# A change to a kernel

A Trainium2 kernel in Tile. Each change is traced through the code before it is run; then its result is given, and at the end why.

## The inputs

From the reference program:

~~~python
D_MODEL = 1024
BATCH = 1
SEQ = 512
DEPTH = 1
POOL_WINDOWS = (2, 4, 8, 16)
POOL_GROUPS = len(POOL_WINDOWS)
POOL_WIDTH = D_MODEL
POOL_GROUP = POOL_WIDTH // POOL_GROUPS
SGU_CHUNK = 128
SGU_WIDTH = D_MODEL
SGU_HEADS = 8
SGU_HEAD_DIM = SGU_WIDTH // SGU_HEADS
N_BRANCHES = 2
IN_WIDTH = POOL_WIDTH + 2 * SGU_WIDTH + N_BRANCHES * D_MODEL
D_FF = 2816
CONV_WIDTH = 3
PLE_DIM = 256
EPS = 1e-6
DEPTH_2 = 2
N_MIXERS = 2
A_HEADS = 16
A_KV_HEADS = 2
A_HEAD_DIM = 64
WINDOW = 128
BLOCK = 128
NUM_BUCKETS = 32
MAX_DISTANCE = 128
B_HEADS = 16
Q_LORA = 256
KV_LORA = 128
QK_NOPE = 64
QK_ROPE = 32
V_DIM = 64
ROPE_BASE = 10000.0
NEG = -1e30
N_A_LAYERS = (DEPTH_2 + 1) // 2
N_B_LAYERS = DEPTH_2 // 2
A_IN_COLS = (A_HEADS + 2 * A_KV_HEADS) * A_HEAD_DIM
B_IN_COLS = Q_LORA + KV_LORA + QK_ROPE
_drawn_inputs = setup_inputs
def setup_inputs(seed=0):
    out = dict(first_inputs(seed))
    for name, value in second_inputs(seed + 1).items():
        if name != "x":
            out[name + "_2"] = value
    return out
def setup_inputs(seed=0):
    import zlib
    import numpy as np
    out = dict(_drawn_inputs(seed))
    spreads = {}
    factors = {'sgu_norm': 8.0,
     'b_spatial': 3.188,
     'conv_b': 3.411,
     'ple_norm': 6.614,
     'a_q_gain_2': 6.822,
     'a_k_gain_2': 6.367,
     'a_sinks_2': 3.137,
     'b_q_norm_2': 8.0,
     'b_kv_norm_2': 5.158,
     'b_q_gain_2': 8.0,
     'b_k_gain_2': 7.998}
    for name, (base, spread) in spreads.items():
        noise = np.random.default_rng([zlib.crc32(name.encode()), seed]).standard_normal(out[name].shape)
        drawn = base * np.exp(spread * noise) if base else spread * noise
        out[name] = __import__('jax').numpy.asarray(drawn.astype(out[name].dtype))
    for name, factor in factors.items():
        out[name] = (out[name] * factor).astype(out[name].dtype)
    return out
~~~

## The kernel

This version passes the check below. Parts that the changes do not touch are left out, as marked.

~~~python
from contextlib import ExitStack
import fractions
import math
import numpy as np
import concourse.bass as bass
import concourse.tile as tile
from concourse import mybir
F32 = mybir.dt.float32
F32R = mybir.dt.float32r
BF16 = mybir.dt.bfloat16
I32 = mybir.dt.int32
AF = mybir.ActivationFunctionType
ALU = mybir.AluOpType
AX = mybir.AxisListType
PSUM = bass.MemoryType.PSUM
DRAM = bass.MemoryType.DRAM
P = 128
S = 512
D = 1024
KD = D // P
DFF = 2816
KF = DFF // P
EPS = 1e-6
WINDOWS = (2, 4, 8, 16)
NEG = -1e30
CH = 1024
AHEAD = 3
FW = 528
INV_2PI = 159154943091895335768883763372514362034459645740456448747667344
TURN = []
for _ in range(5):
    _rest = fractions.Fraction(INV_2PI, 10 ** 63) - sum(map(fractions.Fraction, TURN))
    _unit = fractions.Fraction(2) ** (math.floor(math.log2(_rest)) - 10)
    TURN.append(float(_rest // _unit * _unit))
def _blocks(w, ks, c0, c1):
    return [w[k * P:(k + 1) * P, c0:c1] for k in ks]
def _cat(parts):
    return np.concatenate(parts, axis=1)
def pack_mixer(a):
    w = a["w_in"][0]
    out = []
    def proj(c0):
        out.append(_cat(_blocks(w, range(KD), c0, c0 + P)))
    def pool(g):
        wp = a["w_pool"][0][g]
        out.append(_cat([b for m in range(2) for b in _blocks(wp, range(2), m * P, (m + 1) * P)]))
# ... lines 47 to 57 stand in the diff
        for kk in range(4):
            out.append(_cat(_blocks(w, range(2 * kk, 2 * kk + 2), c0, c0 + 512)))
    for j in range(KD):
        proj(D + j * P)
    for j in range(KD):
        proj(4 * D + j * P)
        out.append(_cat(_blocks(a["w_branch_b"][0], range(KD), j * P, (j + 1) * P)))
    for j in range(KD):
        out.append(_cat(_blocks(a["w_out"][0], range(KD), j * P, (j + 1) * P)))
    return out
def pack_up_down(wa, wb, wd):
    out = []
    def pair(j):
# ... lines 71 to 79 left out
    for j in range(12, KF):
        pair(j)
# ... lines 82 to 86 left out
def pack_ple(a):
    out = []
    for j in range(KD):
        out.append(_cat(_blocks(a["w_ple"][0], range(2), j * P, (j + 1) * P)))
        out.append(_cat(_blocks(a["w_ple_gate"][0], range(KD), j * P, (j + 1) * P)))
    return out
def pack_ffn(which, i):
# ... lines 94 to 111 stand in the diff
    for m in range(3):
        out.append(_cat(_blocks(w, range(KD), m * P, (m + 1) * P)))
    out.append(_cat(_blocks(w, range(KD), 384, 416)))
# ... lines 115 to 123 stand in the diff
    return np.broadcast_to(v.reshape(1, -1), (P, v.size))
def pack_vecs(a):
    one = np.ones(32, np.float32)
    parts = {
        "mix": _cols(a["mix_norm"]),
        "psc": _cols(a["pool_scale"]),
# ... lines 130 to 179 left out
def pack_misc(a):
# ... lines 181 to 185 left out
    prev = np.concatenate([np.zeros((1, 16), np.float32), rb[:-1]])
# ... lines 187 to 198 left out
class Weights:
# ... lines 200 to 205 left out
    def _make(self):
        nc, i = self.nc, self.made
        n = self.sizes[i]
        raw = self.pool.tile([P, CH], F32, name="wr", tag="wr", bufs=3)[:, :n]
        h = self.pool.tile([P, CH], F32R, name="wh", tag="wh", bufs=AHEAD + 1)[:, :n]
        lo = self.pool.tile([P, CH], F32R, name="wl", tag="wl", bufs=AHEAD + 1)[:, :n]
        nc.sync.dma_start(out=raw, in_=self.flat[self.off:self.off + P * n].rearrange("(p n) -> p n", p=P))
        nc.scalar.copy(out=h, in_=raw)
# ... lines 214 to 217 left out
    def next(self, n):
        while self.made < len(self.sizes) and self.made <= self.used + AHEAD:
            self._make()
        assert self.sizes[self.used] == n, (self.used, self.sizes[self.used], n)
        r = self.ready.pop(self.used)
        self.used += 1
        return r
class Core:
    def __init__(self, ctx, tc, A, sizes, vo, co):
        self.tc, self.nc, self.A = tc, tc.nc, A
        nc = tc.nc
        ec = ctx.enter_context
        self.cp = ec(tc.tile_pool(name="c", bufs=1))
# ... lines 231 to 237 stand in the diff
        self.vo, self.co = vo, co
        self.vec = self.cp.tile([P, A["vec"].shape[1]], F32, name="vec")
        self.con = self.cp.tile([P, A["con"].shape[1]], F32, name="con")
        self.ones = self.cp.tile([P, P], F32, name="ones")
        self.mcol = self.cp.tile([P, 1], F32, name="mcol")
        self.x = [self.xp.tile([P, S], F32, name=f"x{j}") for j in range(KD)]
        self.W = Weights(nc, self.wp, A["w"], sizes)
        self.bg = []
# ... lines 246 to 256 left out
    def v(self, name, j=0, n=1):
        i = self.vo[name] + j
        return self.vec[:, i:i + n]
    def f(self, n=S):
        return self.fp.tile([P, FW], F32, name="f", tag="f")[:, :n]
    def op(self):
        t = self.opp.tile([P, 2, S], F32R, name="op", tag="op")
        return t[:, 0], t[:, 1]
    def opf(self):
        return self.opp.tile([P, 2 * S], F32, name="opf", tag="op")
    def ps(self):
        return self.pp.tile([P, S], F32, name="ps", tag="ps")
    def sm(self, tag, shape, dt=F32, bufs=None):
        return self.smp.tile([P] + shape, dt, name=tag, tag=tag, bufs=bufs)
    def scratch(self):
        t, at = self.opf(), [0]
# ... lines 273 to 277 left out
    def step(self, n=1):
        for _ in range(n):
            if self.bg:
                self.bg.pop(0)()
    def mm(self, ps, w, x, start, stop):
        te = self.nc.tensor
        te.matmul(ps, lhsT=w[0], rhs=x[0], start=start, stop=False)
        te.matmul(ps, lhsT=w[0], rhs=x[1], start=False, stop=False)
        te.matmul(ps, lhsT=w[1], rhs=x[0], start=False, stop=stop)
    def proj(self, ops, w, o=0, ps=None):
        ps = ps if ps is not None else self.ps()
        for k in range(len(ops)):
            self.mm(ps, self.wsl(w, o + k * P, P), ops[k], k == 0, k == len(ops) - 1)
        return ps
    def wsl(self, w, o, n):
        return w[0][:, o:o + n], w[1][:, o:o + n]
    def split(self, src, dst=None, scale=None):
        nc = self.nc
        h, lo = dst if dst is not None else self.op()
        if scale is None:
            nc.scalar.copy(out=h, in_=src)
            nc.vector.tensor_tensor(out=lo, in0=src, in1=h.bitcast(F32), op=ALU.subtract)
        else:
            nc.scalar.activation(out=h, in_=src, func=AF.Copy, scale=scale)
            nc.vector.scalar_tensor_tensor(out=lo, in0=src, scalar=scale, in1=h.bitcast(F32),
                                           op0=ALU.mult, op1=ALU.subtract)
        return h, lo
    def rsqrt(self, v, n, tag):
        nc = self.nc
        i = self.sm("rsi", [n], I32)
        y = self.sm(tag, [n])
        t = self.sm("rst", [n])
        nc.vector.tensor_scalar(out=i, in0=v.bitcast(I32), scalar1=1, scalar2=None, op0=ALU.logical_shift_right)
        nc.vector.tensor_scalar(out=y.bitcast(I32), in0=i, scalar1=-1.0, scalar2=float(0x5f3759df),
                                op0=ALU.mult, op1=ALU.add)
        for _ in range(3):
            nc.vector.tensor_tensor(out=t, in0=y, in1=y, op=ALU.mult)
            nc.vector.scalar_tensor_tensor(out=t, in0=t, scalar=-0.5, in1=v, op0=ALU.mult, op1=ALU.mult)
            nc.vector.scalar_tensor_tensor(out=y, in0=t, scalar=1.5, in1=y, op0=ALU.add, op1=ALU.mult)
        return y
    def sumsq(self, srcs):
        nc = self.nc
        acc = None
        for s in srcs:
            q = self.f()
            nc.scalar.activation(out=q, in_=s, func=AF.Square)
            if acc is None:
                acc = q
# ... lines 326 to 330 left out
        ps = self.ps()
# ... lines 332 to 344 left out
        ps = self.ps()
        nc.tensor.matmul(ps, lhsT=self.ones, rhs=dg, start=True, stop=True)
        o = self.f()
        nc.scalar.copy(out=o, in_=ps)
# ... lines 349 to 351 left out
    def mul(self, out, a, b):
        self.nc.vector.tensor_tensor(out=out, in0=a, in1=b, op=ALU.mult)
        return out
    def mixer(self):
        nc, W = self.nc, self.W
        xo = self.operands(self.v("mix", 0, KD))
        rt = self.rstd_tok()
# ... lines 359 to 366 left out
        def window(g, j):
            w = WINDOWS[g]
            ps = self.proj(xo, W.next(CH))
            z = self.f(FW)
            nc.vector.memset(z[:, 0:16], 0.0)
            self.mul(z[:, 16:], ps, rB)
            cur, sh = z, 1
            while sh < w:
                nx = self.f(FW)
                nc.vector.memset(nx[:, 0:16], 0.0)
                nc.gpsimd.tensor_tensor(out=nx[:, 16:], in0=cur[:, 16:], in1=cur[:, 16 - sh:FW - sh], op=ALU.add)
                cur, sh = nx, 2 * sh
            self.mul(cur[:, 16:16 + w - 1], cur[:, 16:16 + w - 1], self.c(f"rc{w}", w - 1))
            o = self.f()
            nc.vector.scalar_tensor_tensor(out=o, in0=cur[:, 16:], scalar=1.0 / w, in1=z[:, 16:],
                                           op0=ALU.mult, op1=ALU.subtract)
            return self.split(o)
        pooled, ya = {}, {}
        def pool(g):
            w = W.next(4 * P)
# ... lines 387 to 408 stand in the diff
            pss = [self.ps() for _ in range(4)]
            for kk in range(4):
                w = W.next(CH)
                for t in range(4):
                    for k2 in range(2):
                        k = 2 * kk + k2
                        self.mm(pss[t], (xo[k][0][:, t * P:(t + 1) * P], xo[k][1][:, t * P:(t + 1) * P]),
                                self.wsl(w, k2 * S, S), k == 0, k == KD - 1)
            for t in range(4):
                g = self.f()
                nc.scalar.activation(out=g, in_=pss[t], func=AF.Gelu, scale=rt[:, t:t + 1])
                vo[t][half] = self.split(g)
                q = self.f()
                nc.scalar.activation(out=q, in_=g, func=AF.Square, accum_out=ss[:, t, half:half + 1])
        sv = self.sm("vsv", [4])
# ... lines 424 to 441 left out
        prev = None
        for h in range(8):
# ... lines 444 to 450 left out
            prev = (h, u)
        s = gate()
        mix(*prev)
        mo = []
        for j in range(KD):
            ps = self.proj(gated, W.next(CH))
            self.mul(s, s, ps)
            nc.vector.tensor_tensor(out=s, in0=s, in1=tt[j], op=ALU.add)
            mo.append(self.split(s))
            if j + 1 < KD:
                s = gate()
        self.out_proj(mo)
    def out_proj(self, ops):
# ... lines 464 to 469 stand in the diff
        def down(half):
            n, w, left = 0, None, 88
            for m in range(KD):
                ps = self.ps()
                for k in range(11):
                    if n % 8 == 0:
                        w = W.next(min(8, left) * P)
                        left -= 8
                    self.mm(ps, self.wsl(w, (n % 8) * P, P), hid[half * 11 + k], k == 0, k == 10)
                    n += 1
                if scale == 1.0:
                    nc.vector.tensor_tensor(out=self.x[m], in0=ps, in1=self.x[m], op=ALU.add)
# ... lines 482 to 492 left out
    def conv_ffn(self):
        nc, W = self.nc, self.W
# ... lines 495 to 508 left out
        def pair(j):
# ... lines 510 to 515 left out
    def ple(self):
        nc, W = self.nc, self.W
        po = []
# ... lines 519 to 524 left out
        for j in range(KD):
            pp = self.proj(po, W.next(2 * P))
# ... lines 527 to 549 left out
    def swiglu(self, xo, rB):
        nc, W = self.nc, self.W
        def pair(j):
# ... lines 553 to 560 left out
    def plan_bias(self):
        nc, A = self.nc, self.A
        self.bias = self.dp.tile([16, P, 4, 2 * P], F32, name="bias")
        st = {}
        def setup():
# ... lines 566 to 573 left out
            self.hi = self.cp.tile([P, np_], F32, name="poshi")
            self.lo = self.cp.tile([P, np_], F32, name="poslo")
            nc.vector.tensor_scalar(out=self.hi, in0=tmp, scalar1=4096.0, scalar2=None, op0=ALU.mult)
            nc.vector.tensor_scalar(out=tmp, in0=pos[:, :np_], scalar1=4095, scalar2=None, op0=ALU.bitwise_and)
            nc.vector.tensor_copy(out=self.lo, in_=tmp)
            nc.vector.tensor_scalar(out=self.lo[:, :S], in0=self.lo[:, :S], scalar1=self.c("th", 1), scalar2=None,
                                    op0=ALU.subtract)
            nc.vector.tensor_tensor(out=d, in0=rbd[:, :64], in1=rbd[:, 64:], op=ALU.subtract)
            self.rbp = []
            for i in range(3):
                b = self.cp.tile([P, 64], BF16, name=f"rbp{i}")
                nc.vector.tensor_copy(out=b, in_=d)
                if i < 2:
# ... lines 587 to 604 stand in the diff
                    nc.tensor.matmul(ps[:, i * 64:(i + 1) * 64], lhsT=g[:, i], rhs=self.rbp[k],
# ... lines 606 to 625 stand in the diff
        nc, W = self.nc, self.W
        xo = self.operands(self.v("mx0", 0, KD))
        rt = self.rstd_tok()
        gq = self.sm("aqg", [1])
        nc.vector.tensor_scalar(out=gq, in0=self.v("aq"), scalar1=0.125, scalar2=None, op0=ALU.mult)
        def tok(pss, w, nk, n, kk):
            for t in range(4):
                for k2 in range(nk):
                    k = nk * kk + k2
# ... lines 635 to 654 stand in the diff
            fs = []
            for t in range(4):
# ... lines 657 to 757 stand in the diff
        def setup():
            sc = self.scratch()
            pi, pf = sc(4, I32), sc(4)
            nc.gpsimd.dma_start(out=pi, in_=self.A["pos"][:, S + P:S + P + 4])
            nc.vector.tensor_copy(out=pf, in_=pi)
            ang = sc(N).rearrange("p (a b) -> p a b", a=4)
            for t in range(4):
                nc.vector.tensor_scalar(out=ang[:, t], in0=self.c("invf", 16), scalar1=pf[:, t:t + 1], scalar2=None,
                                        op0=ALU.mult)
            ang = ang.rearrange("p a b -> p (a b)")
            a1, a2 = sc(N), sc(N)
            nc.vector.tensor_scalar(out=a1, in0=ang, scalar1=4097.0, scalar2=None, op0=ALU.mult)
            nc.vector.tensor_tensor(out=a2, in0=a1, in1=ang, op=ALU.subtract)
            nc.vector.tensor_tensor(out=a1, in0=a1, in1=a2, op=ALU.subtract)
            nc.vector.tensor_tensor(out=a2, in0=ang, in1=a1, op=ALU.subtract)
            acc = sc(N)
            nc.vector.memset(acc, 0.0)
            pr, ki = sc(N), sc(N, I32)
# ... lines 776 to 798 left out
            for nm in ("bqr", "bkr"):
                tc_ = self.cp.tile([P, 4, 32], F32, name="tc" + nm)
                ts_ = self.cp.tile([P, 4, 32], F32, name="ts" + nm)
                for hf in range(2):
                    o, r = slice(16 * hf, 16 * hf + 16), slice(16 - 16 * hf, 32 - 16 * hf)
                    g = self.v(nm, 0, 32)
                    sh = [P, 4, 16]
# ... lines 806 to 809 left out
    def attn_b(self):
        nc, W = self.nc, self.W
        xo = self.operands(self.v("mx1", 0, KD))
        rt = self.rstd_tok()
# ... lines 814 to 819 left out
        def lat(n, name, tag):
            ops, pss = [], []
# ... lines 822 to 826 left out
            acc = self.sumsq(pss)
# ... lines 828 to 836 left out
        cq, rq = lat(2, "bqn", "q")
        ckv, rkv = lat(1, "bkn", "k")
        ckv = ckv[0]
        w = W.next(8 * 32)
        kr, krss = self.sm("bkr0", [4, 32]), self.sm("bkrs", [4])
        ps = self.ps()
        for t in range(4):
            for k in range(KD):
                self.mm(ps[:, t * 32:(t + 1) * 32], (xo[k][0][:, t * P:(t + 1) * P], xo[k][1][:, t * P:(t + 1) * P]),
                        self.wsl(w, k * 32, 32), k == 0, k == KD - 1)
        self.mul(kr, ps[:, 0:P].rearrange("p (a b) -> p a b", a=4), rt.unsqueeze(2).to_broadcast([P, 4, 32]))
        t1 = self.sm("bt1", [4, 32])
        krot = self.sm("bkrot", [4, 32])
        self.mul(t1, kr, kr)
        nc.vector.tensor_reduce(out=krss, in_=t1, axis=AX.X, op=ALU.add)
        tc_, ts_ = self.rope["bkr"]
        self.mul(krot, kr, tc_)
        self.mul(t1[:, :, 0:16], kr[:, :, 16:32], ts_[:, :, 0:16])
        self.mul(t1[:, :, 16:32], kr[:, :, 0:16], ts_[:, :, 16:32])
        nc.vector.tensor_tensor(out=krot, in0=krot, in1=t1, op=ALU.add)
# ... lines 857 to 885 stand in the diff
                                        op=ALU.add)
                sk = self.f(256).rearrange("p (h d) -> p h d", h=4)
                nc.gpsimd.tensor_tensor(out=sk, in0=k3[:, :, :64], in1=k3[:, :, :64], op=ALU.mult)
                nc.vector.tensor_reduce(out=ss[:, t, 4:8], in_=sk, axis=AX.X, op=ALU.add)
                b3 = [P, 4, 16]
                a = self.f(256)
                a3 = a[:, :P].rearrange("p (h d) -> p h d", h=4)
                b_ = a[:, P:].rearrange("p (h d) -> p h d", h=4)
                nc.gpsimd.tensor_tensor(out=a3, in0=q3[:, :, 64:], in1=tcq[:, t].unsqueeze(1).to_broadcast([P, 4, 32]),
                                        op=ALU.mult)
                nc.gpsimd.tensor_tensor(out=b_[:, :, 0:16], in0=q3[:, :, 80:],
                                        in1=tsq[:, t, 0:16].unsqueeze(1).to_broadcast(b3), op=ALU.mult)
                nc.gpsimd.tensor_tensor(out=b_[:, :, 16:], in0=q3[:, :, 64:80],
# ... lines 899 to 925 stand in the diff
            for n in range(4):
# ... lines 927 to 933 stand in the diff
            for n in range(4):
                b, o = where[n]
                w = (n + 1) * P
                nc.scalar.activation(out=e[b][:, o:o + w], in_=pss[b][:, o:o + w], func=AF.Exp, scale=scale,
                                     bias=nm[:, n:n + 1], accum_out=den[:, n:n + 1])
            nc.vector.reciprocal(out=den, in_=den)
# ... lines 940 to 990 stand in the diff
PHASES = [
    (pack_mixer, lambda c: c.mixer()),
    (pack_conv, lambda c: c.conv_ffn()),
    (pack_ple, lambda c: c.ple()),
    (pack_ffn(1, 0), lambda c: c.final_and_ffn()),
# ... lines 996 to 1001 left out
def layout(a, phases):
    vo, vec = pack_vecs(a)
    co, con = pack_consts()
# ... lines 1005 to 1014 left out
    return arrays, vo, co, [ch.shape[1] for ch in chunks]
# ... lines 1016 to 1021 left out
        for _, f in phases:
            f(core)
        core.finish(A["yT"])
def kernel(**inputs):
# ... lines 1026 to 1028 left out
    arrays, vo, co, sizes = layout(a, PHASES)
# ... lines 1030 to 1039 left out
~~~

## The check

Each version is built for the chip and then run in the instruction-level simulator with its race detector on. The run must end, and the outputs must be finite and agree with the reference within bounds. A version can fail by a data race, a semaphore race, a deadlock, NaN or inf, wrong values, a read of memory that it has not written, or a refusal by the build. The simulator fills memory that was never written with NaN and refuses most reads of bytes that still belong to an earlier tile. Tile gives a tile its slot at its first write; tiles of one tag take their slots in the order in which the code first writes them, while other ready work may be reordered; a deadlock over slots is found when the kernel is built.

## Change 1, to the kernel above

~~~diff
--- before.py
+++ after.py
@@ -47,11 +47,11 @@
     for g in range(4):
         for j in range(2):
             proj((2 * g + j) * P)
+            proj(3 * D + (2 * g + j) * P)
         if g:
             pool(g - 1)
     pool(3)
     for j in range(KD):
-        proj(3 * D + j * P)
         out.append(_cat(_blocks(a["w_branch_a"][0], range(KD), j * P, (j + 1) * P)))
     for half in range(2):
         c0 = 2 * D + half * 512
@@ -94,18 +94,19 @@
     def f(a):
         return pack_up_down(a[f"ffn{which}_wg_2"][i], a[f"ffn{which}_wu_2"][i], a[f"ffn{which}_wd_2"][i])
     return f
+def pack_out(w):
+    return [_cat(_blocks(w, range(4 * half, 4 * half + 4), j * P, (j + 1) * P)) for half in range(2) for j in range(KD)]
 def pack_attn_a(a):
     w = a["a_w_in_2"][0]
     out = []
+    for kk in range(2):
+        out.append(_cat(_blocks(w, range(4 * kk, 4 * kk + 4), 1024, 1280)))
+    wq = w[:, :1024].reshape(D, 2, 8, 64).transpose(0, 2, 1, 3).reshape(D, 1024)
     for half in range(2):
         for kk in range(4):
-            out.append(_cat(_blocks(w, range(2 * kk, 2 * kk + 2), half * 512, half * 512 + 512)))
-    for kk in range(2):
-        out.append(_cat(_blocks(w, range(4 * kk, 4 * kk + 4), 1024, 1280)))
+            out.append(_cat(_blocks(wq, range(2 * kk, 2 * kk + 2), half * 512, half * 512 + 512)))
     wo = a["a_w_out_2"][0].reshape(2, 8, 64, D).transpose(1, 0, 2, 3).reshape(D, D)
-    for j in range(KD):
-        out.append(_cat(_blocks(wo, range(KD), j * P, (j + 1) * P)))
-    return out
+    return out + pack_out(wo)
 def pack_attn_b(a):
     w = a["b_w_in_2"][0]
     out = []
@@ -115,9 +116,7 @@
     for g in range(4):
         out.append(_cat(_blocks(a["b_w_uq_2"][0], range(2), g * 384, (g + 1) * 384)))
         out.append(_cat(_blocks(a["b_w_ukv_2"][0], range(1), g * 512, (g + 1) * 512)))
-    for j in range(KD):
-        out.append(_cat(_blocks(a["b_w_out_2"][0], range(KD), j * P, (j + 1) * P)))
-    return out
+    return out + pack_out(a["b_w_out_2"][0])
 def _cols(v):
     return np.ascontiguousarray(v.reshape(-1, P).T)
 def _rows(v):
@@ -231,7 +230,7 @@
         self.xp = ec(tc.tile_pool(name="x", bufs=1))
         self.wp = ec(tc.tile_pool(name="w", bufs=1))
         self.opp = ec(tc.tile_pool(name="op", bufs=24))
-        self.fp = ec(tc.tile_pool(name="f", bufs=16))
+        self.fp = ec(tc.tile_pool(name="f", bufs=15))
         self.smp = ec(tc.tile_pool(name="sm", bufs=2))
         self.pp = ec(tc.tile_pool(name="ps", bufs=8, space=PSUM))
         self.dp = ec(tc.tile_pool(name="dr", bufs=1, space=DRAM))
@@ -387,22 +386,24 @@
             for m in range(2):
                 ps = self.proj(pooled[g], w, m * 2 * P)
                 ya[2 * g + m] = self.split(ps, scale=self.v("psc", 2 * g + m))
-        for g in range(4):
-            pooled[g] = [window(g, j) for j in range(2)]
-            if g:
-                pool(g - 1)
-        pool(3)
-        ya = [ya[j] for j in range(KD)]
-        tt = []
         def gate():
             ps = self.proj(xo, W.next(CH))
             s = self.mul(self.f(), ps, rB)
             nc.scalar.activation(out=s, in_=s, func=AF.Sigmoid)
             return s
+        tt = []
+        for g in range(4):
+            pooled[g] = []
+            for j in range(2):
+                pooled[g].append(window(g, j))
+                tt.append(gate())
+            if g:
+                pool(g - 1)
+        pool(3)
+        ya = [ya[j] for j in range(KD)]
         for j in range(KD):
-            s = gate()
             ps = self.proj(ya, W.next(CH))
-            tt.append(self.mul(s, s, ps))
+            self.mul(tt[j], tt[j], ps)
         vo = [[None] * 2 for _ in range(4)]
         ss = self.sm("vss", [4, 2])
         for half in range(2):
@@ -464,6 +465,9 @@
         for m in range(KD):
             ps = self.proj(ops, self.W.next(CH))
             self.nc.vector.tensor_tensor(out=self.x[m], in0=ps, in1=self.x[m], op=ALU.add)
+    def half_proj(self, ops, m):
+        ps = self.proj(ops, self.W.next(4 * P))
+        self.nc.vector.tensor_tensor(out=self.x[m], in0=ps, in1=self.x[m], op=ALU.add)
     def up_down(self, pair, scale):
         nc, W = self.nc, self.W
         hid = {}
@@ -587,18 +591,20 @@
                     nc.vector.tensor_tensor(out=d, in0=d, in1=b, op=ALU.subtract)
                 self.rbp.append(b)
         def chunk(n, sh, c):
-            if c == 0:
-                st["s"] = [self.opf().rearrange("p (h s) -> p h s", h=8) for _ in range(2)]
+            if c % 2 == 0:
+                st["s"] = [self.f().rearrange("p (h s) -> p h s", h=8) for _ in range(2)]
             i0 = 32 * (n - 1 + sh) + 8 * c
-            t = self.opf().rearrange("p (i q) -> p i q", i=8)
-            sh3 = [P, 8, P]
+            sh3 = [P, 4, P]
             qa, qb = n * P, (n + 1) * P
-            nc.vector.tensor_tensor(out=t, in0=self.hi[:, qa:qb].unsqueeze(1).to_broadcast(sh3),
-                                    in1=self.hi[:, S + i0:S + i0 + 8].unsqueeze(2).to_broadcast(sh3), op=ALU.subtract)
-            nc.vector.tensor_tensor(out=t, in0=t, in1=self.lo[:, qa:qb].unsqueeze(1).to_broadcast(sh3), op=ALU.add)
             g = self.fp.tile([P, 8, P], BF16, name="g", tag="f")
-            nc.vector.tensor_tensor(out=g, in0=t, in1=self.lo[:, S + i0:S + i0 + 8].unsqueeze(2).to_broadcast(sh3),
-                                    op=ALU.is_ge)
+            for i in (0, 4):
+                ia, ib = S + i0 + i, S + i0 + i + 4
+                t = self.f().rearrange("p (i q) -> p i q", i=4)
+                nc.vector.tensor_tensor(out=t, in0=self.hi[:, qa:qb].unsqueeze(1).to_broadcast(sh3),
+                                        in1=self.hi[:, ia:ib].unsqueeze(2).to_broadcast(sh3), op=ALU.subtract)
+                nc.vector.tensor_tensor(out=t, in0=t, in1=self.lo[:, qa:qb].unsqueeze(1).to_broadcast(sh3), op=ALU.add)
+                nc.vector.tensor_tensor(out=g[:, i:i + 4], in0=t, in1=self.lo[:, ia:ib].unsqueeze(2).to_broadcast(sh3),
+                                        op=ALU.is_ge)
             ps = self.ps()
             for i in range(8):
                 for k in range(3):
@@ -606,20 +612,27 @@
                                      start=(k == 0), stop=(k == 2))
             pv = ps.rearrange("p (s h) -> p h s", h=16)
             m = self.c("ma", 32, sh * P + 32 * c).unsqueeze(1).to_broadcast([P, 8, 32])
+            o = 32 * (c % 2)
             for hb in range(2):
-                nc.vector.tensor_tensor(out=st["s"][hb][:, :, 32 * c:32 * c + 32], in0=pv[:, 8 * hb:8 * hb + 8],
+                nc.vector.tensor_tensor(out=st["s"][hb][:, :, o:o + 32], in0=pv[:, 8 * hb:8 * hb + 8],
                                         in1=m, op=ALU.add)
-            if c == 3:
-                for hb in range(2):
-                    nc.gpsimd.dma_start(
-                        out=self.bias[8 * hb:8 * hb + 8, :, n, sh * P:(sh + 1) * P].rearrange("h q s -> q h s"),
-                        in_=st["s"][hb])
+            if c % 2:
+                s0 = sh * P + 32 * (c - 1)
+                st["out"] = [(self.bias[8 * hb:8 * hb + 8, :, n, s0:s0 + 64].rearrange("h q s -> q h s"), st["s"][hb])
+                             for hb in range(2)]
+        def flush():
+            for dst, src in st.pop("out", []):
+                nc.sync.dma_start(out=dst, in_=src)
+        def step(*at):
+            flush()
+            chunk(*at)
         self.bg.append(setup)
         for n in range(4):
             for sh in range(2):
                 if n or sh:
                     for c in range(4):
-                        self.bg.append(lambda n=n, sh=sh, c=c: chunk(n, sh, c))
+                        self.bg.append(lambda n=n, sh=sh, c=c: step(n, sh, c))
+        self.bg.append(flush)
     def transpose(self, ps, src):
         self.nc.tensor.transpose(out=ps, in_=src, identity=self.c("id", P))
     def attn_a(self):
@@ -635,20 +648,42 @@
                     self.mm(pss[t][:, :n], (xo[k][0][:, t * P:(t + 1) * P], xo[k][1][:, t * P:(t + 1) * P]),
                             self.wsl(w, k2 * n, n), k == 0, k == KD - 1)
         def norms(fs, nh, tag):
-            ss = self.sm("ass", [4, 8])
+            ss = self.sm("ass", [4, 8])[:, :, :nh]
             for t in range(4):
-                q = self.f()
-                nc.gpsimd.tensor_tensor(out=q[:, :nh * 64], in0=fs[t][:, :nh * 64], in1=fs[t][:, :nh * 64],
-                                        op=ALU.mult)
-                nc.vector.tensor_reduce(out=ss[:, t, :nh], in_=q[:, :nh * 64].rearrange("p (h d) -> p h d", h=nh),
-                                        axis=AX.X, op=ALU.add)
-            v = ss[:, :, :nh]
-            v2 = self.sm("asv" + tag, [4, nh])
-            nc.vector.tensor_scalar(out=v2, in0=v, scalar1=1.0 / 64, scalar2=EPS, op0=ALU.mult, op1=ALU.add)
-            return self.rsqrt(v2.rearrange("p a b -> p (a b)"), 4 * nh, "ay" + tag).rearrange(
-                "p (a b) -> p a b", a=4)
-        qn = [self.opf().rearrange("p (j k d) -> p j k d", j=8, k=2) for _ in range(4)]
-        for half in range(2):
+                q = self.f(nh * 64)
+                nc.gpsimd.tensor_tensor(out=q, in0=fs[t], in1=fs[t], op=ALU.mult)
+                nc.vector.tensor_reduce(out=ss[:, t], in_=q.rearrange("p (h d) -> p h d", h=nh), axis=AX.X, op=ALU.add)
+            v = self.sm("asv" + tag, [4, nh])
+            nc.vector.tensor_scalar(out=v, in0=ss, scalar1=1.0 / 64, scalar2=EPS, op0=ALU.mult, op1=ALU.add)
+            y = self.rsqrt(v.rearrange("p a b -> p (a b)"), 4 * nh, "ay" + tag).rearrange("p (a b) -> p a b", a=4)
+            for t in range(4):
+                f = fs[t].rearrange("p (h d) -> p h d", h=nh)
+                self.mul(f, f, y[:, t].unsqueeze(2).to_broadcast([P, nh, 64]))
+        def turned(srcs):
+            ps = self.ps()
+            for t in range(4):
+                self.transpose(ps[:, t * P:(t + 1) * P], srcs[t])
+            return ps
+        pss = [self.ps() for _ in range(4)]
+        for kk in range(2):
+            tok(pss, W.next(CH), 4, 256, kk)
+        kf = []
+        vt = self.f()
+        for t in range(4):
+            f = self.f(P)
+            nc.scalar.activation(out=f, in_=pss[t][:, :P], func=AF.Copy, scale=rt[:, t:t + 1])
+            nc.scalar.activation(out=vt[:, t * P:(t + 1) * P], in_=pss[t][:, P:2 * P], func=AF.Copy,
+                                 scale=rt[:, t:t + 1])
+            kf.append(f)
+        norms(kf, 2, "k")
+        kb = [self.opp.tile([P, 2, S], F32R, name="op", tag="op") for _ in range(2)]
+        ps = turned(kf)
+        for g in range(2):
+            r, z = slice(64 * g, 64 * g + 64), slice(64 - 64 * g, 128 - 64 * g)
+            self.split(ps[r], [k[r, g] for k in kb], scale=self.v("ak")[r])
+            for k in kb:
+                nc.scalar.activation(out=k[z, g], in_=self.ones[z, 0:1].to_broadcast([64, S]), func=AF.Copy, scale=0.0)
+        def project(half):
             pss = [self.ps() for _ in range(4)]
             for kk in range(4):
                 tok(pss, W.next(CH), 2, 512, kk)
@@ -657,101 +692,84 @@
                 f = self.f()
                 nc.scalar.activation(out=f, in_=pss[t], func=AF.Copy, scale=rt[:, t:t + 1])
                 fs.append(f)
-            y = norms(fs, 8, "q")
-            for t in range(4):
-                nc.vector.tensor_tensor(out=qn[t][:, :, half], in0=fs[t].rearrange("p (h d) -> p h d", h=8),
-                                        in1=y[:, t].unsqueeze(2).to_broadcast([P, 8, 64]), op=ALU.mult)
-        pss = [self.ps() for _ in range(4)]
-        for kk in range(2):
-            tok(pss, W.next(CH), 4, 256, kk)
-        fs = []
-        vt = self.op()
-        for t in range(4):
-            f = self.f(P)
-            nc.scalar.activation(out=f, in_=pss[t][:, :P], func=AF.Copy, scale=rt[:, t:t + 1])
-            self.split(pss[t][:, P:2 * P], self.wsl(vt, t * P, P), scale=rt[:, t:t + 1])
-            fs.append(f)
-        y = norms(fs, 2, "k")
-        for t in range(4):
-            nc.vector.tensor_tensor(out=fs[t].rearrange("p (h d) -> p h d", h=2),
-                                    in0=fs[t].rearrange("p (h d) -> p h d", h=2),
-                                    in1=y[:, t].unsqueeze(2).to_broadcast([P, 2, 64]), op=ALU.mult)
-        def turned(srcs, gain):
-            ps = self.ps()
-            for t in range(4):
-                self.transpose(ps[:, t * P:(t + 1) * P], srcs[t])
-            return self.split(ps, scale=gain)
-        kT = turned(fs, self.v("ak"))
-        qT = {}
-        ot = {}
-        def qtile(j):
-            qT[j] = turned([qn[t][:, j].rearrange("p k d -> p (k d)") for t in range(4)], gq)
-        def soft(j, kv):
-            h = kv * 8 + j
-            b = self.opf()
-            bv = b.rearrange("p (n s) -> p n s", n=4)
-            nc.sync.dma_start(out=b[:, P:], in_=self.bias[h].rearrange("q n s -> q (n s)")[:, P:])
-            r0 = kv * 64
-            mx = self.sm("amx", [4], bufs=3)
-            s = bv
-            for n2 in range(2):
-                ps = self.ps()
-                for i in range(2):
-                    n = 2 * n2 + i
-                    lo = P if n == 0 else 0
-                    pr = ps[:, i * 256 + lo:(i + 1) * 256]
-                    kr = slice((n - 1) * P + lo, (n + 1) * P)
-                    self.mm(pr, [q[r0:r0 + 64, n * P:(n + 1) * P] for q in qT[j]],
-                            [k[r0:r0 + 64, kr] for k in kT], True, True)
-                    nc.vector.tensor_tensor_reduce(out=s[:, n, lo:], in0=pr, in1=bv[:, n, lo:], op0=ALU.add,
-                                                   op1=ALU.max, scale=1.0, scalar=NEG, accum_out=mx[:, n:n + 1])
-            nm = self.sm("anm", [4], bufs=3)
-            snk = self.v("snk", h)
-            nc.vector.tensor_scalar(out=nm, in0=mx, scalar1=snk, scalar2=-1.0, op0=ALU.max, op1=ALU.mult)
-            den = self.sm("aden", [4], bufs=3)
-            es = self.sm("aes", [4], bufs=3)
+            norms(fs, 8, "q")
+            return fs
+        def soft(j, fs):
+            j4 = j % 4
+            q = self.split(turned([f[:, j4 * P:(j4 + 1) * P] for f in fs]), scale=gq)
+            ss = []
+            for kv in range(2):
+                b = self.opf()
+                nc.sync.dma_start(out=b[:, P:], in_=self.bias[kv * 8 + j].rearrange("q n s -> q (n s)")[:, P:])
+                ss.append(b.rearrange("p (n s) -> p n s", n=4))
+            mx = self.sm("amx", [2, 4], bufs=3)
             for n in range(4):
                 lo = P if n == 0 else 0
-                nc.scalar.activation(out=s[:, n, lo:], in_=s[:, n, lo:], func=AF.Exp, bias=nm[:, n:n + 1],
-                                     accum_out=den[:, n:n + 1])
-            nc.scalar.activation(out=es, in_=nm, func=AF.Exp, bias=snk)
-            nc.vector.tensor_tensor(out=den, in0=den, in1=es, op=ALU.add)
-            nc.vector.reciprocal(out=den, in_=den)
-            nc.gpsimd.tensor_tensor(out=s[:, 0, P:], in0=s[:, 0, P:], in1=den[:, 0:1].to_broadcast([P, P]),
-                                    op=ALU.mult)
-            nc.gpsimd.tensor_tensor(out=s[:, 1:], in0=s[:, 1:],
-                                    in1=den[:, 1:].unsqueeze(2).to_broadcast([P, 3, 256]), op=ALU.mult)
-            return s
-        def pv(j, kv, s):
-            cur, prv = self.ps(), self.ps()
-            for n in range(4):
-                self.transpose(cur[:, n * P:(n + 1) * P], s[:, n, P:])
-                if n:
-                    self.transpose(prv[:, n * P:(n + 1) * P], s[:, n, :P])
-            co = self.split(cur)
-            po = self.op()
-            self.split(prv[:, P:], self.wsl(po, P, 3 * P))
+                ps = self.ps().rearrange("p (k s) -> p k s", k=2)[:, :, lo:]
+                kr = slice((n - 1) * P + lo, (n + 1) * P)
+                self.mm(ps, [z[:, n * P:(n + 1) * P] for z in q], [k[:, :, kr] for k in kb], True, True)
+                for kv in range(2):
+                    s = ss[kv][:, n, lo:]
+                    nc.vector.tensor_tensor_reduce(out=s, in0=ps[:, kv], in1=s, op0=ALU.add, op1=ALU.max, scale=1.0,
+                                                   scalar=NEG, accum_out=mx[:, kv, n:n + 1])
+            for kv in range(2):
+                s = ss[kv]
+                snk = self.v("snk", kv * 8 + j)
+                nm = self.sm("anm", [4], bufs=4)
+                nc.vector.tensor_scalar(out=nm, in0=mx[:, kv], scalar1=snk, scalar2=-1.0, op0=ALU.max, op1=ALU.mult)
+                den = self.sm("aden", [4], bufs=4)
+                es = self.sm("aes", [4], bufs=4)
+                for n in range(4):
+                    lo = P if n == 0 else 0
+                    nc.scalar.activation(out=s[:, n, lo:], in_=s[:, n, lo:], func=AF.Exp, bias=nm[:, n:n + 1],
+                                         accum_out=den[:, n:n + 1])
+                nc.scalar.activation(out=es, in_=nm, func=AF.Exp, bias=snk)
+                nc.vector.tensor_tensor(out=den, in0=den, in1=es, op=ALU.add)
+                nc.vector.reciprocal(out=den, in_=den)
+                nc.gpsimd.tensor_tensor(out=s[:, 0, P:], in0=s[:, 0, P:], in1=den[:, 0:1].to_broadcast([P, P]),
+                                        op=ALU.mult)
+                nc.gpsimd.tensor_tensor(out=s[:, 1:], in0=s[:, 1:],
+                                        in1=den[:, 1:].unsqueeze(2).to_broadcast([P, 3, 256]), op=ALU.mult)
+            return ss
+        ot = {}
+        def pv(j, ss):
             ps = self.ps()
-            for n in range(4):
-                r = ps[:, n * P:(n + 1) * P]
-                self.mm(r, self.wsl(vt, n * P, P), self.wsl(co, n * P, P), True, n == 0)
-                if n:
-                    self.mm(r, self.wsl(vt, (n - 1) * P, P), self.wsl(po, n * P, P), False, True)
-            if kv == 0:
-                ot[j] = self.op()
-            rows = slice(kv * 64, kv * 64 + 64)
-            self.split(ps[rows], [o[rows] for o in ot[j]])
-        items = [(j, kv) for j in range(8) for kv in range(2)]
+            for kv in range(2):
+                s = ss[kv]
+                pc, pp = self.ps(), self.ps()
+                for n in range(4):
+                    self.transpose(pc[:, n * P:(n + 1) * P], s[:, n, P:])
+                    if n:
+                        self.transpose(pp[:, n * P:(n + 1) * P], s[:, n, :P])
+                cur, prv = self.f(), self.f()
+                nc.scalar.copy(out=cur, in_=pc)
+                nc.vector.tensor_copy(out=prv[:, P:], in_=pp[:, P:])
+                c = slice(64 * kv, 64 * kv + 64)
+                for n in range(4):
+                    r = ps[c, n * P:(n + 1) * P]
+                    nc.tensor.matmul(r, lhsT=vt[:, n * P:(n + 1) * P][:, c], rhs=cur[:, n * P:(n + 1) * P],
+                                     start=True, stop=(n == 0))
+                    if n:
+                        nc.tensor.matmul(r, lhsT=vt[:, (n - 1) * P:n * P][:, c], rhs=prv[:, n * P:(n + 1) * P],
+                                         start=False, stop=True)
+            ot[j] = self.split(ps)
+        fs = [project(0), None]
         prev = None
-        for j, kv in items:
-            if kv == 0:
-                qtile(j)
-            s = soft(j, kv)
+        for j in range(8):
+            ss = soft(j, fs[j // 4])
+            if j == 0:
+                fs[1] = project(1)
             if prev is not None:
                 pv(*prev)
-            prev = (j, kv, s)
+            prev = (j, ss)
+            if j > 4:
+                for m in (2 * j - 10, 2 * j - 9):
+                    self.half_proj([ot[k] for k in range(4)], m)
         pv(*prev)
-        self.out_proj([ot[j] for j in range(8)])
+        for m in (6, 7):
+            self.half_proj([ot[k] for k in range(4)], m)
+        for m in range(KD):
+            self.half_proj([ot[k] for k in range(4, 8)], m)
     def plan_rope(self):
         nc = self.nc
         N = 64
@@ -857,29 +875,29 @@
         tcq, tsq = self.rope["bqr"]
         scale = 96.0 ** -0.5
         def group(g):
-            wq = W.next(2 * 384)
-            wkv = W.next(512)
-            qs, ks = [], []
-            vs = [self.op() for _ in range(2)]
-            ss = self.sm("bss", [4, 8])
-            for t in range(4):
+            st = {"q": [], "k": [], "v": self.opf(), "ss": self.sm("bss", [4, 8])}
+            def tile_(t):
+                if t == 0:
+                    st["wq"] = W.next(2 * 384)
+                    st["wkv"] = W.next(512)
+                ss = st["ss"]
                 tk = slice(t * P, (t + 1) * P)
                 ps = self.ps()
                 for k in range(2):
-                    self.mm(ps[:, :384], (cq[k][0][:, tk], cq[k][1][:, tk]), self.wsl(wq, k * 384, 384), k == 0, k == 1)
+                    self.mm(ps[:, :384], (cq[k][0][:, tk], cq[k][1][:, tk]), self.wsl(st["wq"], k * 384, 384),
+                            k == 0, k == 1)
                 q = self.f(384)
                 nc.scalar.activation(out=q, in_=ps[:, :384], func=AF.Copy, scale=rq[:, t:t + 1])
                 ps = self.ps()
-                self.mm(ps, (ckv[0][:, tk], ckv[1][:, tk]), wkv, True, True)
+                self.mm(ps, (ckv[0][:, tk], ckv[1][:, tk]), st["wkv"], True, True)
                 kf = self.f(384)
                 k3 = kf.rearrange("p (h d) -> p h d", h=4)
                 q3 = q.rearrange("p (h d) -> p h d", h=4)
                 p3 = ps.rearrange("p (h d) -> p h d", h=4)
                 rk = rkv[:, t:t + 1]
                 nc.scalar.activation(out=k3[:, :, :64], in_=p3[:, :, :64], func=AF.Copy, scale=rk)
-                for i in range(2):
-                    vd = [z.rearrange("p (t h d) -> p t h d", t=4, h=2)[:, t] for z in vs[i]]
-                    self.split(p3[:, 2 * i:2 * i + 2, 64:], vd, scale=rk)
+                nc.scalar.activation(out=st["v"][:, t * 256:(t + 1) * 256].rearrange("p (h d) -> p h d", h=4),
+                                     in_=p3[:, :, 64:], func=AF.Copy, scale=rk)
                 sq = self.f(384)
                 nc.gpsimd.tensor_tensor(out=sq, in0=q, in1=q, op=ALU.mult)
                 nc.vector.tensor_reduce(out=ss[:, t, 0:4], in_=sq.rearrange("p (h d) -> p h d", h=4), axis=AX.X,
@@ -899,27 +917,34 @@
                                         in1=tsq[:, t, 16:].unsqueeze(1).to_broadcast(b3), op=ALU.mult)
                 nc.gpsimd.tensor_tensor(out=q3[:, :, 64:], in0=a3, in1=b_, op=ALU.add)
                 nc.gpsimd.tensor_copy(out=k3[:, :, 64:], in_=krot[:, t].unsqueeze(1).to_broadcast([P, 4, 32]))
-                qs.append(q3)
-                ks.append(k3)
-            nc.vector.tensor_tensor(out=ss[:, :, 4:8], in0=ss[:, :, 4:8],
-                                    in1=krss.unsqueeze(2).to_broadcast([P, 4, 4]), op=ALU.add)
-            sv = ss.rearrange("p a b -> p (a b)")
-            nc.vector.tensor_scalar(out=sv, in0=sv, scalar1=1.0 / 96, scalar2=EPS, op0=ALU.mult, op1=ALU.add)
-            y = self.rsqrt(sv, 32, "by").rearrange("p (a b) -> p a b", a=4)
-            for t in range(4):
-                self.mul(qs[t], qs[t], y[:, t, 0:4].unsqueeze(2).to_broadcast([P, 4, 96]))
-                self.mul(ks[t], ks[t], y[:, t, 4:8].unsqueeze(2).to_broadcast([P, 4, 96]))
-            return qs, ks, vs
-        def turned(srcs, gain):
+                st["q"].append(q3)
+                st["k"].append(k3)
+                if t == 3:
+                    nc.vector.tensor_tensor(out=ss[:, :, 4:8], in0=ss[:, :, 4:8],
+                                            in1=krss.unsqueeze(2).to_broadcast([P, 4, 4]), op=ALU.add)
+                    sv = ss.rearrange("p a b -> p (a b)")
+                    nc.vector.tensor_scalar(out=sv, in0=sv, scalar1=1.0 / 96, scalar2=EPS, op0=ALU.mult, op1=ALU.add)
+                    y = self.rsqrt(sv, 32, "by").rearrange("p (a b) -> p a b", a=4)
+                    for i in range(4):
+                        for nm, o in (("q", 0), ("k", 4)):
+                            self.mul(st[nm][i], st[nm][i], y[:, i, o:o + 4].unsqueeze(2).to_broadcast([P, 4, 96]))
+            st["tile"] = tile_
+            return st
+        def turned(srcs):
             ps = self.ps()
             for t in range(4):
                 self.transpose(ps[:96, t * P:(t + 1) * P], srcs[t])
-            h, lo = self.op()
-            return self.split(ps[:96], (h[:96], lo[:96]), scale=gain[:96])
-        def soft(qT, kT):
+            return ps[:96]
+        where = [(0, 0), (1, 0), (0, P), (2, 0)]
+        dst = [(0, 0), (1, 0), (2, 0), (1, 3 * P)]
+        def soft(st, hd):
+            qT, kT = self.f()[:96], self.f()[:96]
+            nc.scalar.activation(out=qT, in_=turned([q[:, hd] for q in st["q"]]), func=AF.Copy,
+                                 scale=self.v("bq")[:96])
+            nc.vector.tensor_scalar(out=kT, in0=turned([k[:, hd] for k in st["k"]]), scalar1=self.v("bk")[:96],
+                                    scalar2=None, op0=ALU.mult)
             e = [self.f() for _ in range(3)]
             pss = [self.ps() for _ in range(3)]
-            where = [(0, 0), (1, 0), (0, P), (2, 0)]
             mx = self.sm("bmx", [4], bufs=3)
             den = self.sm("bden", [4], bufs=3)
             nm = self.sm("bnm", [4], bufs=3)
@@ -927,7 +952,7 @@
                 b, o = where[n]
                 w = (n + 1) * P
                 pr = pss[b][:, o:o + w]
-                self.mm(pr, [q[:, n * P:(n + 1) * P] for q in qT], [k[:, :w] for k in kT], True, False)
+                nc.tensor.matmul(pr, lhsT=qT[:, n * P:(n + 1) * P], rhs=kT[:, :w], start=True, stop=False)
                 nc.tensor.matmul(pr[:, n * P:], lhsT=idb, rhs=mbb, start=False, stop=True)
                 nc.vector.tensor_reduce(out=mx[:, n:n + 1], in_=pr, axis=AX.X, op=ALU.max)
             nc.vector.tensor_scalar(out=nm, in0=mx, scalar1=-scale, scalar2=None, op0=ALU.mult)
@@ -940,51 +965,57 @@
             for n in range(4):
                 b, o = where[n]
                 w = (n + 1) * P
-                nc.gpsimd.tensor_tensor(out=e[b][:, o:o + w], in0=e[b][:, o:o + w],
-                                        in1=den[:, n:n + 1].to_broadcast([P, w]), op=ALU.mult)
+                r = e[b][:, o:o + w]
+                if n == 3:
+                    nc.vector.tensor_scalar(out=r, in0=r, scalar1=den[:, n:n + 1], scalar2=None, op0=ALU.mult)
+                else:
+                    nc.gpsimd.tensor_tensor(out=r, in0=r, in1=den[:, n:n + 1].to_broadcast([P, w]), op=ALU.mult)
             return e
-        def pv(vT, hh, e, out):
-            where = [(0, 0), (1, 0), (0, P), (2, 0)]
-            dst = [(0, 0), (1, 0), (2, 0), (1, 3 * P)]
+        ot = {}
+        acc = {}
+        def pv(st, hd, e, pair):
             pss = [self.ps() for _ in range(3)]
             for n in range(4):
                 b, o = where[n]
-                for st in range(n + 1):
-                    db, do = dst[st]
-                    c = do + (n - st) * P
-                    self.transpose(pss[db][:, c:c + P], e[b][:, o + st * P:o + (st + 1) * P])
-            pt = [self.op() for _ in range(3)]
-            for b, w in ((0, 4 * P), (1, 4 * P), (2, 2 * P)):
-                self.split(pss[b][:, :w], self.wsl(pt[b], 0, w))
-            ps = self.ps()
-            for st in range(4):
-                db, do = dst[st]
-                w = (4 - st) * P
-                self.mm(ps[:, st * P:], self.wsl(vT, st * P, P), self.wsl(pt[db], do, w), st == 0, st == 3)
-            rows = slice(hh * 64, hh * 64 + 64)
-            self.split(ps[rows], [o[rows] for o in out])
-        ot = []
+                for t in range(n + 1):
+                    db, do = dst[t]
+                    c = do + (n - t) * P
+                    self.transpose(pss[db][:, c:c + P], e[b][:, o + t * P:o + (t + 1) * P])
+            pt = [self.f() for _ in range(3)]
+            nc.scalar.copy(out=pt[0], in_=pss[0])
+            nc.vector.tensor_copy(out=pt[1], in_=pss[1])
+            nc.scalar.copy(out=pt[2][:, :2 * P], in_=pss[2][:, :2 * P])
+            if hd % 2 == 0:
+                acc[pair] = self.ps()
+            ps = acc[pair][(hd % 2) * 64:(hd % 2) * 64 + 64]
+            for t in range(4):
+                db, do = dst[t]
+                w = (4 - t) * P
+                nc.tensor.matmul(ps[:, t * P:], lhsT=st["v"][:, t * 256 + hd * 64:t * 256 + hd * 64 + 64],
+                                 rhs=pt[db][:, do:do + w], start=(t == 0), stop=(t == 3))
+            if hd % 2:
+                ot[pair] = self.split(acc.pop(pair))
+        cur = group(0)
+        for t in range(4):
+            cur["tile"](t)
         pend = []
+        filled = 0
         for g in range(4):
-            qs, ks, vs = group(g)
-            for i in range(2):
-                for hh in range(2):
-                    hd = 2 * i + hh
-                    qT = turned([q[:, hd] for q in qs], self.v("bq"))
-                    kT = turned([k[:, hd] for k in ks], self.v("bk"))
-                    e = soft(qT, kT)
-                    if hh == 0:
-                        ot.append(None)
-                    pend.append((vs[i], hh, e, len(ot) - 1))
-                    if len(pend) > 1:
-                        self._pv_b(pv, pend.pop(0), ot)
-        self._pv_b(pv, pend.pop(0), ot)
-        self.out_proj(ot)
-    def _pv_b(self, pv, it, ot):
-        vT, hh, e, j = it
-        if ot[j] is None:
-            ot[j] = self.op()
-        pv(vT, hh, e, ot[j])
+            nxt = group(g + 1) if g < 3 else None
+            for hd in range(4):
+                e = soft(cur, hd)
+                if nxt is not None:
+                    nxt["tile"](hd)
+                pend.append((cur, hd, e, 2 * g + hd // 2))
+                if len(pend) > 1:
+                    pv(*pend.pop(0))
+                if g == 3:
+                    for m in (2 * hd, 2 * hd + 1):
+                        self.half_proj([ot[k] for k in range(4)], m)
+            cur = nxt
+        pv(*pend.pop(0))
+        for m in range(KD):
+            self.half_proj([ot[k] for k in range(4, 8)], m)
     def finish(self, y):
         for j in range(KD):
             self.nc.sync.dma_start(out=y[j * P:(j + 1) * P, :], in_=self.x[j])
~~~

### Trace

1. Hunks in order.
- `pack_mixer`: gate chunks move beside the window chunks.
- `pack_out`, `pack_attn_a`: K/V first, Q columns permuted, output weights as 16 chunks of 512.
- `pack_attn_b`: uses `pack_out`.
- Pool `f`: 16 slots become 15.
- `mixer`: `tt` tiles (tag f) are made during the windows.
- `half_proj`: new, one `ps` tile and `W.next(4 * P)`.
- `chunk`, `flush`: staging in tag f, DMA to `bias` deferred, on sync.
- `attn_a`: fp32 `vt`, `kb` (tag op), paired heads, column-half PSUM outputs.
- `group`: per-tile closure, V in one `opf`.
- `attn_b` `soft`, `pv`, loop: `qT`, `kT`, `pt` move from tag op to tag f, and the next group is prefetched.

2. Weight order. Mixer packs window, gate, window, gate, pool(g-1), and consumes in that order. After `pool(3)` come 8 branch chunks, matching `self.proj(ya, W.next(CH))`. `attn_a` takes 2 K/V chunks, 4 for `project(0)`, 4 for `project(1)`, then `half_proj` m = 0,1 (j=5), 2,3, 4,5, then 6,7, then 0..7: 16 chunks in `pack_out` order. `attn_b` takes 768 then 512 at `t == 0` of each group, then m = 0..7 at g=3 and 8 more. The sequences agree.

3. Mixer, tag f: does holding `tt` exhaust 15 slots? At the last window (g=3, j=1, w=16) `tt` holds 7 and `rB` 1. The window holds `z`, `cur`, `nx`, later `o`: at most 4 needed together. That is 12. In the V stage there are 8 `tt`, `rB`, `g` and `q`: 11. The spatial mixing lines are left out; `tt` was already held across them, with one slot more.

4. `plan_bias`. `self.f()` is 512 wide; h=8 gives s=64, and `o = 32 * (c % 2)` fills 0:32 and 32:64. `s0` for sh=1, c=3 is 128+64=192, covering 192:256. `t` as i=4 × 128 = 512 fits. `flush()` runs before `chunk` rebinds `st["s"]`, and `st["out"]` keeps the old tiles; the last `flush` is appended. For n=0, sh=0 nothing is written, and the load `b[:, P:]` skips those bytes. Between background steps 2 f slots stay held. The calls of `self.step` are left out.

5. `attn_a` layout. `reshape(D, 2, 8, 64).transpose(0, 2, 1, 3)` puts columns as (j, kv, d), so block `j4` of half `j // 4` holds heads j and 8+j. `kb[.][r, g]` gets K head g on rows 64g..64g+63, and `k[z, g]` is written with `ones` × 0.0; both halves are written before the read. Contracting 128 rows against `k[:, :, kr]` gives head kv*8+j in `ps[:, kv]`, matching `self.bias[kv * 8 + j]`. Widths: n=0 is 2×128, n≥1 is 2×256=512, one bank. The split's vector op reads `ps[r]` and `h[r]`, one PSUM input.

6. `attn_a` `pv`. For kv=1 the output `ps[64:128, ...]` starts at partition 64. The Trainium skill, "PSUM — Partial Sum Buffer", states that a starting matmul clears bits only on the quadrants it writes and leaves data alone. Each n starts and stops before n+1, so no open sum loses its bits. `prv[:, :P]` is unwritten, and it is read only for n≥1. Tag f peak is `vt` 1 + `fs` 8 + `cur`, `prv` 2 = 11. PSUM in `pv` is 3 tiles, `project` 4. `ot[0..3]` exist after j=4, before `half_proj` at j=5.

7. `attn_b` values. V column `t * 256 + hd * 64` is written by `tile_(t)` and read in `pv` after all four tiles. `ps[:, t * P:]`: t=0 starts over 512 columns, and t=1..3 add to 384, 256, 128 columns. Even heads use partitions 0–63 and odd heads 64–127 of `acc[pair]`, independent quadrants. At g=3, hd=0, `pv` has just closed pair 5, so `ot[0..3]` exist.

8. `attn_b`, tag f: can 15 slots carry the pipeline? Lifetimes: `q` and `kf` of a group (8 tiles) live until `soft(st, 3)` transposes them. `e` (3 tiles) lives until its `pv`, which is traced one trip later, after the next `soft`. `qT`, `kT` live until the four score matmuls. First writes of tag f follow code order, so `pt` of `pv(hd-1)` comes after `e` of `soft(hd)` and after the tiles of `nxt["tile"](hd)`.

9. Trips for g=0; C is the current group's 8.
- hd=0 `soft`: C 8 + `qT`,`kT` 2 + `e0` 3 = 13; the scores finish before Exp (`nm` needs all four `mx`), so `qT`,`kT` are free: 11. `tile_(0)`: `q`, `kf` make 13, `sq`, `sk`, `a` are short-lived, 14–15. No `pv`. Held: 8+2+3 = 13.
- hd=1 `soft`: `qT`,`kT` make 15. The score matmuls run and free both: 13. `e1[0]` is written at n=0 (14), `e1[1]` at n=1 (15), n=2 reuses `e1[0]`, and n=3 writes `e1[2]`: the 16th.

10. Recount of that moment: C 8, next group `q`,`kf` of tile 0 2, `e0` 3, `e1[0]`, `e1[1]` 2 = 15. Which can be freed? C waits on `soft(cur, 2)` and `soft(cur, 3)`, whose `qT` is written later in tag order than `e1[2]`. The next group's tiles are read in g=1. `e1[0]`, `e1[1]` are read by `pv(1)`.

11. Is `e0` a way out? Its last readers are the transposes in `pv(0)`, `self.transpose(pss[db][:, c:c + P], e[b]...)`, which write PSUM, not tag f. Their `pss` come in tag-ps order after the two `ps` of `tile_(1)`, whose matmuls need only weights and a bank. Banks: `soft(1)` turned 2 (freed), scores 3 (one is held until `e1[2]`), `tile_(1)` 2 (held), `pv(0)` 3: at most 8. So the transposes run and `e0` is freed, correcting step 10. Held: 8+2+3 = 13 with `e1` complete.

12. Continue hd=1. `tile_(1)`: `q` makes 14, `kf` 15. Then `sq = self.f(384)` needs a 16th. Holders: C 8, next group 4, `e1` 3. `e1` is freed by the transposes of `pv(1)`, whose `pss` follow in tag-ps order: `acc[0]` of `pv(0)` (its first write needs `pt[0]`, tag f, ordered after `sq`), then the banks of `soft(2)` and `tile_(2)`. So `pv(1)` cannot start before `sq` has a slot, and `sq` has none until `pv(1)` or `soft(cur, 3)` runs. The wait is circular. Any tile held from the left-out lines would only bring it earlier.

13. Does the count depend on the cut to 15? At hd=2 the holders would be 8 + 6 + `e2` 3 = 17 before `sq`, beyond 16 as well. The cause is the prefetch of `nxt` into tag f.

14. Weighing. Weight order, indices and PSUM groups close in steps 2–7. The new fp32 and partition-64 matmuls show no breach in the printed lines. The slot cycle of step 12 holds on every schedule and would be found when the kernel is built, before any simulated value. The forecast is a deadlock over tag f in `attn_b`, at `sq` in `tile_(1)` of group 1.

Verdict before the run: it deadlocks (chance of passing: 4 in 100).

### Result

The version deadlocked.

~~~text
DeadlockException: Deadlock detected!
Tile wh_16368 (needed by I-16371, InstTensorCopy from kernel.py::212) is waiting for a slot of tag 'wh' (without tag= or offset=, a tile's tag is its name) of pool 'w' (bufs=4); all of that tag's slots are held by wh_16051, wh_16167, wh_16173, wh_16362.
Tile wr_17195 (needed by I-17198, InstDMACopy from kernel.py::211) is waiting for a slot of tag 'wr' (without tag= or offset=, a tile's tag is its name) of pool 'w' (bufs=3); all of that tag's slots are held by wr_16367, wr_16765, wr_16771.
Tile f_16462 (needed by I-16463, InstTensorTensor from kernel.py::902) is waiting for a slot of tag 'f' (without tag= or offset=, a tile's tag is its name) of pool 'f' (bufs=15); all of that tag's slots are held by f_16185, f_16191, f_16213, f_16219, f_16241, f_16247, f_16269, f_16275, f_16380, f_16386, f_16415, f_16416, f_16417, f_16453, f_16459.
If the tiles on a line above must be live at the same time, raise bufs= for their tag or give some of them another tag.
  line 1066, in kernel: with tile.TileContext(nc) as tc:
~~~

## Trying a fix

Step 12 found it: `f_16462` is `sq` at line 902, and the 15 holders are the current group's eight, `f_16185` to `f_16275`, three `e` tiles, `f_16415` to `f_16417`, and the next group's `f_16380`, `f_16386`, `f_16453`, `f_16459`. The `wh` and `wr` lines are likely consequences.

~~~diff
--- before.py
+++ after.py
@@ -887,9 +887,10 @@
                     self.mm(ps[:, :384], (cq[k][0][:, tk], cq[k][1][:, tk]), self.wsl(st["wq"], k * 384, 384),
                             k == 0, k == 1)
-                q = self.f(384)
+                qk = self.opf()
+                q = qk[:, :384]
                 nc.scalar.activation(out=q, in_=ps[:, :384], func=AF.Copy, scale=rq[:, t:t + 1])
                 ps = self.ps()
                 self.mm(ps, (ckv[0][:, tk], ckv[1][:, tk]), st["wkv"], True, True)
-                kf = self.f(384)
+                kf = qk[:, 384:768]
                 k3 = kf.rearrange("p (h d) -> p h d", h=4)
                 q3 = q.rearrange("p (h d) -> p h d", h=4)
~~~

Each token tile keeps `q` and `kf` in one 1024-wide `op` slot, using 768 columns. Tag `f` then holds six `e` tiles plus at most three short-lived ones. Tag `op` peaks near 18 of 24: `cq` and `ckv` 3, V 2, query and key 8, `ot` 5. Pool sizes stay unchanged. The remaining risks are left-out `op` holders and errors in values or bounds never yet simulated. Chance of passing: 83 in 100.

The patched version passed the check.

The run confirms that 15 `f` slots suffice once `q` and `kf` share an `op` slot, and shows no space or value fault; it was not run on a chip. The patch cures the fault and keeps the prefetch, giving up 256 unused columns in each such slot and a separate release of `q` and `kf`. The forecast's "at most three short-lived ones" holds in code order; reordered work may hold more. Neither edit was run alone.

## Why change 1 failed

The deciding rule is Tile's, stated with the check: a tile takes its slot at its first write, and tiles of one tag are first written in code order. Before the change `q` and `kf` were also in tag `f`, but `group(g)` was traced after the soft passes of the previous group's four heads, so only one group's eight had to be live.

On a chip. The build stops while the instructions are being ordered, so no program exists and nothing reaches a chip.

The trace in hindsight. Step 12 decided it, and its count matches the ids in the message. Step 10 gave only part of the reason for the eight being held: their last readers are the transposes in `turned`, which write tag `ps` and do not themselves read `qT`; at `sq` of `tile_(1)` those transposes are stuck because their `ps` tiles follow `acc[pair]` and the score banks of `soft(cur, 2)`, whose first matmul needs its `qT`. Step 11's release of `e0` is borne out, since only one run of three consecutive ids is listed. Step 12's doubt about tiles held from left-out lines is settled: the fifteen are accounted for without any. Step 3 rested on left-out lines for the spatial mixing and for the tag of `rB`, step 4 on the left-out `self.step` calls. Step 13's count of 17 at hd=2 was not run, and it does not show a cycle: at hd=2 `pv(1)` opens no new `acc[pair]`, so the transposes of `soft(cur, 3)` need only PSUM banks and can free the eight. Its answer on the cut still stands by the printed code, though it was not run either: with 16 slots the same fifteen are held when `pv(0)` writes its `pt` tiles, and `pt[2]` finds no slot, since `pt[1]` is kept until the matmul at t=3, which follows the one that reads `pt[2]`. The patched version leaves the indices and weight order of steps 2 to 7 unchanged, and its pass showed no second fault.

To carry over. When a change prefetches the next group's tiles into a tag that still holds the current group's, count the live tiles of that tag trip by trip against `bufs`. For each holder, check whether its last reader depends, directly or through the order of another tag such as `ps`, on a tile that is first written later in tag order than the waiting one.
